# FFN output accumulation: the shared Strassen-Winograd block is added by the Vector engine straight from PSUM, replacing the Scalar-engine copies and GpSimd adds

A Trainium2 kernel in raw Bass, reviewed for correctness before it was run.

## The reference

~~~python
import math
import jax, jax.numpy as jnp
from jax import lax
import numpy as np
D_MODEL = 1024
BATCH = 1
SEQ = 1024
DEPTH = 1
DEC_BATCH = 8
DEC_SEQ = 8
PAST_LEN = 8192
PAGE_SIZE = 128
H_A = 4
DK_A = D_MODEL // 16
DV_A = D_MODEL // 8
GATE_RANK = 16
GATE_NORM = 16.0
H_B = 4
DK_B = D_MODEL // 8
DV_B = D_MODEL // 8
D_FF = -(-8 * D_MODEL // (3 * 256)) * 256
CHUNK = 32
EPS = 1e-6
SPLIT_SIZES = (H_A * DK_A, H_A * DK_A, H_A * DV_A, H_A * DV_A, GATE_RANK,
               H_B * DK_B, H_B * DK_B, H_B * DV_B, H_B * DV_B)
D_IN = sum(SPLIT_SIZES)
kernel_name = "hymba_gla_hgrn2_step"
def rmsnorm(x, g):
    xf = x.astype(jnp.float32)
    y = xf * lax.rsqrt(jnp.mean(xf * xf, axis=-1, keepdims=True) + EPS) * g.astype(jnp.float32)
    return y.astype(x.dtype)
def head_rmsnorm(o, g):
    return o * lax.rsqrt(jnp.mean(o * o, axis=-1, keepdims=True) + EPS) * g.astype(jnp.float32)
def chunk_gated_linear(q, k, v, log_a, s0):
    B, T, H, K = q.shape
    n = -(-T // CHUNK)
    pad = n * CHUNK - T
    f32 = jnp.float32
    q, k, v, log_a = (t.astype(f32) for t in (q, k, v, log_a))
    if pad:
        pw = ((0, 0), (0, pad), (0, 0), (0, 0))
        q, k, v, log_a = (jnp.pad(t, pw) for t in (q, k, v, log_a))
    def to_chunks(t):
        return t.reshape(B, n, CHUNK, H, t.shape[-1]).transpose(1, 0, 3, 2, 4)
    qc, kc, vc = to_chunks(q), to_chunks(k), to_chunks(v)
    bc = jnp.cumsum(to_chunks(log_a), axis=3)
    mask = jnp.tril(jnp.ones((CHUNK, CHUNK), dtype=bool))
    def step(S, xs):
        qi, ki, vi, bi = xs
        q_in = qi * jnp.exp(bi)
        k_in = ki * jnp.exp(-bi)
        att = jnp.where(mask, jnp.einsum('bhtk,bhsk->bhts', q_in, k_in), 0.0)
        o = jnp.einsum('bhtk,bhkv->bhtv', q_in, S) + jnp.einsum('bhts,bhsv->bhtv', att, vi)
        b_last = bi[:, :, -1:, :]
        S = jnp.exp(b_last[:, :, 0, :])[..., None] * S + jnp.einsum(
            'bhsk,bhsv->bhkv', ki * jnp.exp(b_last - bi), vi)
        return S, o
    S, o = lax.scan(step, s0.astype(f32), (qc, kc, vc, bc))
    o = o.transpose(1, 0, 3, 2, 4).reshape(B, n * CHUNK, H, -1)[:, :T]
    return o, S
def mixer(h, s_gla, s_hgrn, w_in, w_a2, b_a, lb, onorm_a, onorm_b, w_o):
    B, T, _ = h.shape
    idx, acc = [], 0
    for s in SPLIT_SIZES[:-1]:
        acc += s
        idx.append(acc)
    p = h @ w_in
    qa, ka, va, ga, lra, qb, fb, ib, gb = jnp.split(p.astype(jnp.float32), idx, axis=-1)
    qa = qa.reshape(B, T, H_A, DK_A) * (DK_A ** -0.5)
    ka = ka.reshape(B, T, H_A, DK_A)
    va = va.reshape(B, T, H_A, DV_A)
    log_alpha = jax.nn.log_sigmoid(lra @ w_a2.astype(jnp.float32) + b_a.astype(jnp.float32)) / GATE_NORM
    log_alpha = log_alpha.reshape(B, T, H_A, DK_A)
    oa, sa = chunk_gated_linear(qa, ka, va, log_alpha, s_gla)
    oa = head_rmsnorm(oa, onorm_a) * jax.nn.silu(ga.reshape(B, T, H_A, DV_A))
    qb = jax.nn.silu(qb.reshape(B, T, H_B, DK_B))
    f = lb + (1.0 - lb) * jax.nn.sigmoid(fb.reshape(B, T, H_B, DK_B))
    kb = 1.0 - f
    ib = ib.reshape(B, T, H_B, DV_B)
    ob, sb = chunk_gated_linear(qb, kb, ib, jnp.log(f), s_hgrn)
    ob = head_rmsnorm(ob, onorm_b) * jax.nn.silu(gb.reshape(B, T, H_B, DV_B))
    o = jnp.concatenate([oa.reshape(B, T, H_A * DV_A), ob.reshape(B, T, H_B * DV_B)], axis=-1)
    return o.astype(h.dtype) @ w_o, sa, sb
def swiglu(h, w1, w3, w2):
    return (jax.nn.silu(h @ w1) * (h @ w3)) @ w2
def trunk(x, s_gla, s_hgrn, norm_mix, w_in, w_a2, b_a, lb_all, onorm_a, onorm_b, w_o,
          norm_ffn, w1, w3, w2, norm_final):
    sa_list, sb_list = [], []
    for l in range(DEPTH):
        lb = lb_all[l].reshape(H_B, DK_B)
        m, sa, sb = mixer(rmsnorm(x, norm_mix[l]), s_gla[l], s_hgrn[l], w_in[l], w_a2[l], b_a[l],
                          lb, onorm_a[l], onorm_b[l], w_o[l])
        x = x + m
        x = x + swiglu(rmsnorm(x, norm_ffn[l]), w1[l], w3[l], w2[l])
        sa_list.append(sa)
        sb_list.append(sb)
    return rmsnorm(x, norm_final), jnp.stack(sa_list), jnp.stack(sb_list)
def setup_inputs(seed: int = 0) -> dict:
    key = jax.random.key(seed)
    ks = jax.random.split(key, 20)
    f32 = jnp.float32
    nrm = lambda k, shape, s: jax.random.normal(k, shape, f32) * s
    return {
        "x_prompt": nrm(ks[0], (BATCH, SEQ, D_MODEL), 1.0),
        "x_sample": nrm(ks[1], (DEC_BATCH, DEC_SEQ, D_MODEL), 1.0),
        "state_gla": nrm(ks[2], (DEPTH, DEC_BATCH, H_A, DK_A, DV_A), 2.0),
        "state_hgrn": nrm(ks[3], (DEPTH, DEC_BATCH, H_B, DK_B, DV_B), 0.5),
        "norm_mix": 1.0 + nrm(ks[4], (DEPTH, D_MODEL), 0.02),
        "w_in": nrm(ks[5], (DEPTH, D_MODEL, D_IN), D_MODEL ** -0.5),
        "w_a2": nrm(ks[6], (DEPTH, GATE_RANK, H_A * DK_A), GATE_RANK ** -0.5),
        "b_a": nrm(ks[7], (DEPTH, H_A * DK_A), 0.01),
        "lb_param": nrm(ks[8], (DEPTH + 1, H_B * DK_B), 1.0),
        "onorm_a": 1.0 + nrm(ks[9], (DEPTH, DV_A), 0.02),
        "onorm_b": 1.0 + nrm(ks[10], (DEPTH, DV_B), 0.02),
        "w_o": nrm(ks[11], (DEPTH, D_MODEL, D_MODEL), D_MODEL ** -0.5),
        "norm_ffn": 1.0 + nrm(ks[12], (DEPTH, D_MODEL), 0.02),
        "w1": nrm(ks[13], (DEPTH, D_MODEL, D_FF), D_MODEL ** -0.5),
        "w3": nrm(ks[14], (DEPTH, D_MODEL, D_FF), D_MODEL ** -0.5),
        "w2": nrm(ks[15], (DEPTH, D_FF, D_MODEL), D_FF ** -0.5),
        "norm_final": 1.0 + nrm(ks[16], (D_MODEL,), 0.02),
    }
def reference(x_prompt, x_sample, state_gla, state_hgrn, norm_mix, w_in, w_a2, b_a, lb_param,
              onorm_a, onorm_b, w_o, norm_ffn, w1, w3, w2, norm_final):
    lb_all = jnp.cumsum(jax.nn.softmax(lb_param.astype(jnp.float32), axis=0), axis=0)
    zeros_a = jnp.zeros((DEPTH, BATCH, H_A, DK_A, DV_A), jnp.float32)
    zeros_b = jnp.zeros((DEPTH, BATCH, H_B, DK_B, DV_B), jnp.float32)
    weights = (norm_mix, w_in, w_a2, b_a, lb_all, onorm_a, onorm_b, w_o, norm_ffn, w1, w3, w2, norm_final)
    y_prompt, sa_p, sb_p = trunk(x_prompt, zeros_a, zeros_b, *weights)
    y_sample, sa_s, sb_s = trunk(x_sample, state_gla, state_hgrn, *weights)
    return (y_prompt, y_sample, sa_p, sb_p, sa_s, sb_s)
_drawn_inputs = setup_inputs
def setup_inputs(seed=0):
    import zlib
    import numpy as np
    out = dict(_drawn_inputs(seed))
    spreads = {}
    factors = {'b_a': 8.0, 'onorm_a': 6.138, 'onorm_b': 6.118, 'norm_ffn': 4.385, 'norm_final': 2.863}
    for name, (base, spread) in spreads.items():
        noise = np.random.default_rng([zlib.crc32(name.encode()), seed]).standard_normal(out[name].shape)
        drawn = base * np.exp(spread * noise) if base else spread * noise
        out[name] = __import__('jax').numpy.asarray(drawn.astype(out[name].dtype))
    for name, factor in factors.items():
        out[name] = (out[name] * factor).astype(out[name].dtype)
    return out
~~~

## The kernel before

This version passed the check below.

Parts that the change does not touch are left out, as marked.

~~~python
from contextlib import ExitStack
import concourse.bass as bass
from concourse import mybir
F32 = mybir.dt.float32
F32R = mybir.dt.float32r
U32 = mybir.dt.uint32
ACT = mybir.ActivationFunctionType
ALU = mybir.AluOpType
P = 128
D = 1024
KT_D = D // P
SEQ = 1024
HALF = 512
SB, ST = 8, 8
NS = SB * ST
NTOK = SEQ + NS
HA, KA = 4, 64
HB = 4
NH = HA + HB
NH_0 = NH - 2
V = 128
RANK = 16
RANK2 = 2 * RANK
SLOTS = HA // 2 + HB
DFF = 2816
GROUPS = DFF // 256
CH = 32
SC = 128
NSC = HALF // SC
NCH = SC // CH
EPS = 1e-6
GATE_NORM = 16.0
A_UNITS, V_UNITS, G_UNITS, O_UNITS = 6, 4, 4, 4
L_UNIT = A_UNITS
L_SIZE = KT_D * RANK2
# ... lines 36 to 38 left out
HALF_UNITS = O0_UNIT + O_UNITS
F0_UNIT = 2 * HALF_UNITS
A_TILES = 2 * (A_UNITS + G_UNITS)
QT, KTL, GT = 0, SLOTS, 2 * SLOTS
FT = KTL + HA // 2
C_ID, C_ONE, C_CAUSAL = 0, 128, 256
C_M32 = 384
C_SMASK = C_M32 + SLOTS * SC
C_BMASK = C_SMASK + NS
C_ALL = C_BMASK + SB
C_M8 = C_ALL
C_STORED = C_M8 + SLOTS * NS
V_GMIX, V_GFFN, V_BA, V_LB, V_ONA, V_ONB, V_ALL = 0, 8, 16, 18, 26, 27, 28
PLACE = [4, 5, 6, 7, 0, 1, 2, 3, 8]
FF_CHUNKS = [(0, 384), (384, 384), (768, 320)]
def half_tiles(h):
    tiles = [(PLACE[4 * h + j], P, j * P) for j in range(4)]
    return tiles + [(8, NS, HALF)] if h == 0 else tiles
FINAL_TILES = [3, 0, 4, 1, 5, 2, 8, 7, 6]
PAIRS = [(0, 3), (1, 4), (2, 5), (6, 7)]
A11, A12, S3, A22, S1, S2, S4 = range(7)
B11, B21, B22, T1, T2, T3, T4 = range(7)
A21 = S1
PRODUCTS = [(A11, B11), (S1, T1), (S3, T3), (S2, T2), (A12, B21), (A22, T4), (S4, B22)]
ADDED = [(0, 0, 0), (1, 1, 0), (2, 0, 1), (4, 0, 0), (5, 1, 0), (6, 0, 1)]
PAIR_PE, PAIR_DVE, PAIR_ACT = 7, 6, 4
Y_PE, Y_DVE, Y_ACT = 4 * PAIR_PE + 2, 4 * PAIR_DVE + 2, 4 * PAIR_ACT
MAIN, REST = slice(0, 384), slice(384, 512)
ORDER = [0, 2, 4, 5, 1, 3, 6, 7]
A_PLACES = [(g, at, ORDER[4 * g + at]) for at in (0, 1) for g in (0, 1)]
B_PLACES = [(g, at, ORDER[4 * g + at]) for g in (0, 1) for at in (2, 3)]
S_ORDER = [4, 5, 2, 3, 0, 1]
S_PLACES = [[0, 2, 1, 3], [4, 5, 6, 7]]
G_COLS = [[(0, 256), (256, 256 + NS)], [(0, HALF)]]
G_PIECES = [[(2, 4, 2, 2), (0, 3, 2, 4), (0, 3, 2, 4), (0, 3, 1, 0)],
            [(1, 1, 1, 2), (0, 1, 1, 2), (0, 1, 1, 2), (0, 2, 1, 0)]]
V_BANKS = [[(4, 5, 6, 7, 2), (0, 1, 3, 2, 7)], [(0, 1, 2, 6), (4, 5, 0, 1)]]
Z_BANKS = [(3, 1), (3, 7)]
# ... lines 77 to 100 left out
def build(nc, x_prompt, x_sample, state_gla, state_hgrn, wstream_a, wstream_l, wstream_b, wstream_f,
          consts, pvec, w_a2, norm_final,
          y_prompt, y_sample, new_gla_p, new_hgrn_p, new_gla_s, new_hgrn_s):
    with ExitStack() as ctx:
        def sem(name):
            return ctx.enter_context(nc.semaphore(name))
        def tensor(scope, name, shape, dt=F32):
            return scope.enter_context(nc.sbuf_tensor(name, shape, dt))
# ... lines 109 to 188 left out
        sq_p = b_flat.rearrange("p (s b w) -> p s b w", s=SLOTS, b=SB)
        sq_in, sk_out = (x.rearrange("p s b w -> p (s b) w")[:, :, 0:ST] for x in (sq_p, sk_p[:]))
        k_place = [p_main[:, c, KTL + 2:KTL + 6, :] for c in range(NSC)]
        s_att = k_place[0].rearrange("p a t -> p (a t)").rearrange("p (n t) -> p n t", n=NH)
        ps = ctx.enter_context(nc.psum_tensor("ps", [P, 8, 512], F32))
        raw_one = p_main[:, NSC - 1].rearrange("p a t -> p (a t)")[:, 0:2048]
        y_copy = con[:, 0:1024].rearrange("p (s t) -> p s t", s=2)
        s_all = con[:, 1024:1024 + 3 * NS].rearrange("p (k t) -> p k t", k=3)
        nf = raw0[:, 0:D]
        y_junk = raw0[:, D:2 * D]
        y_fold = w_all[0:NS, 0:D]
        ident = con[:, C_ID:C_ID + P]
        ones = con[:, C_ONE:C_ONE + P]
        causal = con[:, C_CAUSAL:C_CAUSAL + P].bitcast(U32)
        m32 = con[:, C_M32:C_M32 + SLOTS * SC]
        m8 = p_samp[:, GT:GT + SLOTS, :].rearrange("p a t -> p (a t)")
        smask = con[0:NS, C_SMASK:C_SMASK + NS].bitcast(U32)
        bmask = con[0:NS, C_BMASK:C_BMASK + SB]
        fq = [fac[:, j, :, 0:4] for j in range(2)]
        gk = [fac[:, j, :, 4:8] for j in range(2)]
# ... lines 209 to 263 left out
        fold_act, fold_dve = sem("sample_upper_copied"), sem("sample_folded")
        step_pe, silu_f, gm_done, gh_done, gl_done = (
            sem("ffn_step_done"), sem("ffn_silu"), sem("ffn_gated"), sem("ffn_g_hi"), sem("ffn_g_lo"))
        gc_done, gsh_done, gs_done = sem("ffn_g_sums"), sem("ffn_sample_hi"), sem("ffn_sample_lo")
        w1_used, t_done = sem("ffn_w1_used"), sem("ffn_w2_sums")
        gss_done = sem("ffn_sample_sum")
        xt_done, y_act, y_pool = sem("residuals_changed"), sem("ffn_out_copied"), sem("ffn_out_c22")
        post_pool, post_dve = sem("outputs_changed_back"), sem("last_outputs_changed_back")
        y_pe, y_dve = sem("ffn_out_done"), sem("ffn_out_added")
        sqf, lnf, rsf, yf_done = (
            sem("final_squares"), sem("final_ln_mean"), sem("final_rstd"), sem("final_y"))
        block = ctx.enter_context(nc.Block())
        def half(h, size=NS):
            return size if h == 0 else 0
        @block.sync
        def _(sp):
# ... lines 280 to 283 left out
            load_pair(0)
            sp.dma_start(con[:, 0:C_M32], consts[:, 0:C_M32]).then_inc(id_ld, 16)
            sp.dma_start(raw0[:], wstream_a[0]).then_inc(raw0_ld, 16)
            sp.dma_start(pv[:], pvec).then_inc(pv_ld, 16)
# ... lines 288 to 319 left out
            for h in range(2):
                u0 = h * HALF_UNITS
                for r in range(O0_UNIT):
# ... lines 323 to 325 left out
                    if u == 2:
                        sp.dma_start(con[:, C_M32:], consts[:, C_M32:C_ALL]).then_inc(c_ld, 16)
                        sp.dma_start(m8, consts[:, C_M8:]).then_inc(c_ld, 16)
                        for part in range(2):
# ... lines 330 to 379 left out
            with sp.Fori(1, GROUPS) as i:
                for part in range(3):
                    sp.wait_ge(lo_done, i * 3 + (F0_UNIT + part))
                    sp.dma_start(raw0[:], wstream_f[bass.ds(i * 3 + part, 1)].rearrange("u p c -> p (u c)")
                                 ).then_inc(raw0_ld, 16)
            sp.wait_ge(lo_done, GROUPS * 3 + F0_UNIT)
            sp.dma_start(nf, norm_final.partition_broadcast(P)).then_inc(nf_ld, 16)
            for n, t in enumerate(FINAL_TILES):
# ... lines 388 to 403 left out
        IN_HALVES = [0, V0_UNIT, HALF_UNITS + V0_UNIT]
# ... lines 405 to 421 left out
        N_STAGES = 4
# ... lines 423 to 427 left out
        def _(pool):
            nc.gpsimd.memset(eps_t, EPS).then_inc(eps_set, 1)
            nc.gpsimd.memset(fac[:], 1.0).then_inc(ones_fac, 1)
            nc.gpsimd.memset(state[:], 0.0).then_inc(zero_state, 1)
            for h in range(2):
                pool.wait_ge(lo_done, HALF_UNITS * h + L_UNIT + 1)
                s = slot_of(HALF_UNITS * h + L_UNIT)
                hi, lo = (w[s][:, 0:L_SIZE].rearrange("p (k n) -> p k n", k=KT_D)[:, :, RANK:RANK2]
                          for w in (whi, wlo))
                nc.gpsimd.tensor_copy(hi, lo).then_inc(paired, 1)
                pool.wait_ge(ev_v, HALF_UNITS * h + L_UNIT + 3)
                pool.wait_ge(ev_a, 2 + act_copies_before(HALF_UNITS * h + L_UNIT))
                parts = [p_main[:, :, 0:2, :]] + ([p_samp[:, 0:2, :]] if h == 0 else [])
                for part in parts:
                    last = nc.gpsimd.tensor_scalar(part, part, KA ** -0.5, None, ALU.mult)
                last.then_inc(qs_done, 1)
                pool.wait_ge(la_done, h + 1)
                nc.gpsimd.memset(att[:], 0.0).then_inc(zero_att, 1)
                def factors(C):
                    j = C % 2
                    pool.wait_ge(e1_done, 3 * (C + 1))
                    if C == 0:
                        pool.wait_ge(ones_fac, 1)
                    if C >= 2:
                        pool.wait_ge(st_done, C - 1)
                        pool.wait_ge(prep_done, C - 1)
                        pool.wait_ge(pool_k, C - 1)
                        pool.wait_ge(pool_q, C - 1)
                    nc.gpsimd.tensor_copy(fq[j][:, :, 1:2], ech[j][:, :, 0:1])
                    nc.gpsimd.tensor_tensor(fq[j][:, :, 2:3], ech[j][:, :, 0:1], ech[j][:, :, 1:2], ALU.mult)
                    nc.gpsimd.tensor_copy(gk[j][:, :, 2:3], ech[j][:, :, 3:4])
                    nc.gpsimd.tensor_tensor(gk[j][:, :, 1:2], ech[j][:, :, 3:4], ech[j][:, :, 2:3], ALU.mult)
                    nc.gpsimd.tensor_copy(g64[j][:, :, 0:1], ech[j][:, :, 1:2])
                    nc.gpsimd.tensor_copy(f64[j][:, :, 1:2], ech[j][:, :, 2:3]).then_inc(fac_a, 1)
                    pool.wait_ge(fac_a, C + 1)
                    nc.gpsimd.tensor_tensor(fq[j][:, :, 3:4], fq[j][:, :, 2:3], ech[j][:, :, 2:3], ALU.mult)
                    nc.gpsimd.tensor_tensor(gk[j][:, :, 0:1], gk[j][:, :, 1:2], ech[j][:, :, 1:2], ALU.mult)
                    nc.gpsimd.tensor_tensor(dtot[j], fq[j][:, :, 2:3], gk[j][:, :, 1:2], ALU.mult).then_inc(fac_b, 1)
                def decay_k(C):
                    j = C % 2
                    pool.wait_ge(fac_b, C + 1)
                    pool.wait_ge(prep1_done, C + 1)
                    nc.gpsimd.tensor_tensor(
                        e_neg[h].rearrange("p s (c t) -> p s c t", c=NCH),
                        k_out[h].rearrange("p s (c t) -> p s c t", c=NCH),
                        gk[j].unsqueeze(3).broadcast_to((P, SLOTS, NCH, CH)), ALU.mult).then_inc(pool_k, 1)
                def decay_q(C):
                    c, j = C % NSC, C % 2
                    pool.wait_ge(fac_b, C + 1)
                    pool.wait_ge(att_pe, 2 * (C + 1))
                    q = p_main[:, c, QT:QT + SLOTS, :].rearrange("p s (c t) -> p s c t", c=NCH)
                    nc.gpsimd.tensor_tensor(
# ... lines 480 to 483 left out
                for c in range(NSC):
# ... lines 485 to 487 left out
                    if h == 0 and c == NSC - 1:
                        pool.wait_ge(on_dve, 4)
                        nc.gpsimd.memset(s_att, 0.0)
                        nc.gpsimd.memset(sq_p, 0.0).then_inc(s_zero, 1)
                    if c + 1 < NSC:
                        decay_k(C0 + c + 1)
                if h == 0:
                    pool.wait_ge(s_on, 1)
                    pool.wait_ge(sg_dve, 1)
                    nc.gpsimd.tensor_tensor(s_gate, p_samp[:, 0:NH, :],
                                            p_samp[:, GT:GT + NH, :], ALU.mult).then_inc(s_og, 1)
            pairs = [[x_res[:, PLACE[t], :] for t in pair] for pair in PAIRS]
            pool.wait_ge(xn_done, tiles_before(N_STAGES))
            for x1, x2 in pairs:
                nc.gpsimd.tensor_tensor(x2[:, 0:512], x2[:, 512:D], x2[:, 0:512], ALU.subtract).then_inc(xt_done, 1)
                nc.gpsimd.tensor_tensor(x1[:, 512:D], x2[:, 512:D], x1[:, 512:D], ALU.subtract).then_inc(xt_done, 1)
            def add_copies(i, p, at, first=False):
                x = pairs[p][1][:, 512:D]
                for m in range(4):
                    pool.wait_ge(y_act, i * Y_ACT + (at + m + 1))
                    if not (first and m == 0):
                        pool.wait_ge(y_pool, i * Y_ACT + (at + m))
                    nc.gpsimd.tensor_tensor(x, y_copy[:, m % 2, :], x, ALU.add).then_inc(y_pool, 1)
            def change_back(p):
                x1, x2 = pairs[p]
                end = GROUPS - 1
                pool.wait_ge(y_pool, end * Y_ACT + (p + 1) * PAIR_ACT)
                for m, x in enumerate((x2[:, 0:512], x1[:, 512:D])):
                    pool.wait_ge(y_dve, end * Y_DVE + p * PAIR_DVE + 5 + m)
                    nc.gpsimd.tensor_tensor(x, x2[:, 512:D], x, ALU.subtract).then_inc(post_pool, 1)
            def group(i, last=False, first=False):
                if not first:
                    add_copies(i, 3, 3 * PAIR_ACT - Y_ACT)
                for p in range(3):
                    add_copies(i, p, p * PAIR_ACT, first and p == 0)
                    if last:
                        change_back(p)
            group(0, first=True)
            with pool.Fori(1, GROUPS - 1) as i:
                group(i)
            group(GROUPS - 1, last=True)
            add_copies(GROUPS - 1, 3, 3 * PAIR_ACT)
        def turns_before(n):
            return sum(KT_D * bool(stage_parts(m)[0]) + bool(stage_parts(m)[1]) for m in range(n))
        def row_groups(n):
            main, samp = stage_parts(n)[:2]
            first = main[0][0]
            pieces = [(first, 2, P), (first + 2, 2, P)] if n == 0 else [(first, 4, P)]
            return pieces + ([(8, 1, NS)] if samp else [])
        def groups_before(n):
            return sum(len(row_groups(m)) for m in range(n))
        def first_tiles(group):
            main, samp = stage_parts(0)[:2]
            return (main + [samp])[2 * group:2 * group + 2]
        def sum_place(C, g, samp=False):
            if samp:
                return p_samp[:, KTL + 2:KTL + 6, :] if g == 0 else b_samp[:, 0:4, :]
# ... lines 545 to 553 left out
        def by_two(ap):
            return ap.rearrange("p (a b) t -> p a b t", a=2)
        def bank_of(pe_at, j):
            pair_at = pe_at % Y_PE - (2 if pe_at == 3 * PAIR_PE + 2 else 0)
            return 4 + (pair_at + j) % 4
# ... lines 559 to 561 left out
        def _(act):
# ... lines 563 to 582 left out
            def squares(n):
# ... lines 584 to 600 left out
                for m, (place, num, rows) in enumerate(row_groups(n)):
# ... lines 602 to 606 left out
                    inverse_root(ms[0:rows, place:place + num], rs[0:rows, place:place + num],
                                 lnms_done, groups_before(n) + m + 1, rs_done)
            def first_squares(group):
                tiles = first_tiles(group)
                for m, (place, rows, x, scratch) in enumerate(tiles):
                    if group == 0 and m == 0:
                        act.wait_ge(x0_ld, 16)
                    else:
                        act.wait_ge(x_ld[group], 16 * (1 if group == 0 else len(tiles)))
                    nc.scalar.activation(scratch, x, ACT.Square,
                                         accum_out=ms[0:rows, place:place + 1]).then_inc(sq_done, 1)
                place, num, rows = row_groups(0)[group]
                act.wait_ge(sq_done, 2 * group + num)
                inverse_root(ms[0:rows, place:place + num], rs[0:rows, place:place + num],
                             lnms_done, group + 1, rs_done)
# ... lines 622 to 680 left out
            def gate_tiles(h, c, at):
                last_q = len(G_COLS[h]) - 1
                for n in g_pieces(h, c, at):
# ... lines 684 to 700 left out
                    nc.scalar.activation(tile, tile, ACT.Exp, scale=-1.0).then_inc(gs_act, 1)
            def rstd(C, g, bank, count, ln_sem, rn_sem, width, samp=False):
                place = sum_place(C, g, samp)
                nc.scalar.activation(place, bank, ACT.Ln, scale=1.0 / V, bias=eps_t).then_inc(ln_sem, 1)
# ... lines 705 to 719 left out
            for h in range(2):
# ... lines 721 to 815 left out
                for c in range(NSC):
                    C = C0 + c
# ... lines 818 to 858 left out
                else:
# ... lines 860 to 880 left out
                    for g in range(2):
                        so = ps[:, 0, 4 * NS * g:4 * NS * (g + 1)].rearrange("p (n t) -> p n t", n=4)
                        nc.scalar.activation(s_tiles(g), by_two(so), ACT.Copy).then_inc(s_ocp, 1)
                        nc.scalar.activation(sum_place(0, g, True), so, ACT.Square).then_inc(s_osq, 1)
                if h == 0:
                    split_hi(u0 + O0_UNIT + 2)
# ... lines 887 to 906 left out
            def silu(i, st):
                act.wait_ge(step_pe, i * 6 + (st + 1))
                b, s = (A11, A12, A21, A22, slice(A11, A21 + 1, A21 - A11), slice(A12, A22 + 1, A22 - A12))[st], st % 2
                if st < 4:
                    nc.scalar.activation(g_all[:, b, MAIN], ps[:, 2 * s, MAIN], ACT.Silu).then_inc(silu_f, 1)
                else:
                    nc.scalar.activation(g_all[:, b, REST], ps[:, 2 * s, 0:256].rearrange("p (b t) -> p b t", b=2), ACT.Silu)
                    nc.scalar.activation(s_all[:, s, :], ps[:, 2 * s, 256:256 + NS], ACT.Silu).then_inc(silu_f, 1)
            def copies(i, act_at, pe_at, first=False, products=range(4)):
                for j in products:
                    act.wait_ge(y_pe, i * Y_PE + (pe_at + j + 1))
                    if not (first and j < 2):
                        act.wait_ge(y_pool, i * Y_ACT + (act_at + j - 1))
                    nc.scalar.activation(y_copy[:, j % 2, :], ps[:, bank_of(pe_at, j), :], ACT.Copy).then_inc(y_act, 1)
            def blocks_hi(i, st):
                if st < 2:
                    act.wait_ge(gm_done, i * 6 + (st + 3))
                else:
                    act.wait_ge(gc_done, i * 8 + {2: 1, 3: 4, 5: 8}[st])
                first, end, cols = {0: (A11, A12, MAIN), 1: (A12, S3, MAIN), 2: (S3, A22, MAIN),
                                    3: (A22, 7, MAIN), 5: (0, 7, REST)}[st]
                nc.scalar.activation(g_hi[:, first:end, cols], g_all[:, first:end, cols], ACT.Copy).then_inc(gh_done, 1)
            def split_w2(i):
# ... lines 930 to 932 left out
                nc.scalar.activation(w2_hi[:, B21:T1, :].rearrange("p b n -> p (b n)"), raw0[:, 1024:2048], ACT.Copy)
                nc.scalar.activation(w2_hi[:, T1:7, :], w2_all[:, T1:7, :], ACT.Copy).then_inc(hi_done, 1)
            def split_w1(i):
                act.wait_ge(raw0_ld, i * 48 + 16 * (F0_UNIT + 3))
# ... lines 937 to 942 left out
            def ffn_group(i, first=False, last=False):
                for st in range(5):
                    if st or not first:
                        silu(i, st)
                    if st < 4:
                        blocks_hi(i, st)
                    if st == 1:
                        if not first:
                            copies(i, 3 * PAIR_ACT - Y_ACT, 3 * PAIR_PE - Y_PE)
                        split_w2(i)
                copies(i, 0, 0, first)
                if not last:
                    split_w1(i)
                    silu(i, 5)
                    for p in (1, 2):
                        copies(i, p * PAIR_ACT, p * PAIR_PE)
                    split_w3(i)
                    blocks_hi(i, 5)
                else:
                    copies(i, PAIR_ACT, PAIR_PE)
                    silu(i, 5)
                    blocks_hi(i, 5)
            act.wait_ge(raw0_ld, 16 * (F0_UNIT + 1))
            act.wait_ge(used, F0_UNIT)
            nc.scalar.activation(whi[1][:], raw0[:], ACT.Copy).then_inc(hi_done, 1)
            squares(3)
            silu(0, 0)
            for k in range(KT_D + 1):
                turned_hi(3, k)
            ffn_group(0, first=True)
            with act.Fori(1, GROUPS - 1) as i:
                ffn_group(i)
            ffn_group(GROUPS - 1, last=True)
            act.preload_act_table_set("natural_log_exp_and_others")
            end = GROUPS - 1
            for n, t in enumerate(FINAL_TILES):
                rows = P if t < 8 else NS
                if n < 4:
                    copies(end, 2 * PAIR_ACT, 2 * PAIR_PE, products=[n])
                elif n < 6:
                    copies(end, 3 * PAIR_ACT, 3 * PAIR_PE + 2, products=[2 * n - 8, 2 * n - 7])
                if n < 6:
                    act.wait_ge(post_pool, n + 1)
                elif t == 8:
                    act.wait_ge(y_dve, end * Y_DVE + 3 * PAIR_DVE + 2)
                    fold(y_fold)
                    act.wait_ge(fold_dve, 2)
                elif n == 7:
                    act.wait_ge(post_dve, 1)
                if n:
# ... lines 993 to 1007 left out
        def _(dve):
            def split_lo(u):
# ... lines 1010 to 1018 left out
                nc.vector.tensor_tensor(wlo[s][:, first:size], raw_of(u)[:, first:size],
                                        whi[s][:, first:size].bitcast(F32), ALU.subtract).then_inc(lo_done, 1)
            def scale(n, group=0):
                parts = [stage_parts(n)[0], [stage_parts(n)[1]]][group]
                dve.wait_ge(rs_done, groups_before(n) + group + 1)
                for place, rows, x, scratch in parts:
                    nc.vector.tensor_scalar(scratch, x, rs[0:rows, place:place + 1], None,
                                            ALU.mult).then_inc(xn_done, 1)
            def first_scale(group):
                dve.wait_ge(rs_done, group + 1)
                for place, rows, x, scratch in first_tiles(group):
                    nc.vector.tensor_scalar(scratch, x, rs[0:rows, place:place + 1], None,
# ... lines 1031 to 1056 left out
            def fold(count, scratch):
                dve.wait_ge(fold_act, count)
                nc.vector.tensor_tensor(x_res[0:NS, 8, :], x_res[0:NS, 8, :], scratch, ALU.add).then_inc(fold_dve, 1)
            def first_out_lo(h):
                dve.wait_ge(oh0_act, h + 1)
# ... lines 1062 to 1176 left out
            for h in range(2):
# ... lines 1178 to 1194 left out
                if h == 0:
# ... lines 1196 to 1213 left out
                    dve.wait_ge(lb_e, 1)
                    nc.vector.tensor_tensor(lbw[:, 2, :], lbw[:, 0, :], lbw[:, 1, :], ALU.add).then_inc(lb_v, 1)
                    dve.wait_ge(lb_v, 2)
                    nc.vector.reciprocal(lbw[:, 2, :], lbw[:, 2, :]).then_inc(lb_v, 1)
                    dve.wait_ge(lb_v, 3)
                    nc.vector.tensor_tensor(lb, lbw[:, 0, :], lbw[:, 2, :], ALU.mult).then_inc(lb_v, 1)
                    dve.wait_ge(lb_v, 4)
                    nc.vector.tensor_scalar(omlb, lb, -1.0, 1.0, ALU.mult, ALU.add).then_inc(lb_v, 1)
                    dve.wait_ge(lb_v, 5)
                    evacuate(0, 1)
# ... lines 1224 to 1280 left out
                def cumsum(c):
                    if c < NSC:
                        b = b_main[:, c].rearrange("p s t -> p (s t)")
                        nc.vector.tensor_tensor_scan(b, m32, b, 0.0, ALU.mult, ALU.add).then_inc(b_done, 1)
                    else:
                        b = b_samp[:].rearrange("p s t -> p (s t)")
                        nc.vector.tensor_tensor_scan(b, m8, b, 0.0, ALU.mult, ALU.add).then_inc(s_b, 1)
                dve.wait_ge(c_ld, 64)
                dve.wait_ge(lnf_done, 2 if h == 0 else 3)
# ... lines 1290 to 1307 left out
                for c in range(NSC):
                    C = C0 + c
# ... lines 1310 to 1449 left out
            dve.sem_inc(gm_done, 2)
            def add(out, a, b, op, done):
                nc.vector.tensor_tensor(out, a, b, op).then_inc(done, 1)
            def blocks_lo(i, first, end, cols, hi):
# ... lines 1454 to 1496 left out
            def w2_sums(i):
# ... lines 1498 to 1501 left out
                dve.wait_ge(t_done, i * 4 + 1)
                add(w2_all[:, T2, :], b22, w2_all[:, T1, :], ALU.subtract, t_done)
                dve.wait_ge(t_done, i * 4 + 3)
                add(w2_all[:, T4, :], w2_all[:, T2, :], b21, ALU.subtract, t_done)
            def w2_lows(i):
                dve.wait_ge(hi_done, i * 3 + (F0_UNIT + 3))
                hi = w2_hi[:].bitcast(F32)
                nc.vector.tensor_tensor(w2_lo[:, B11, :], raw0[:, 0:512], hi[:, B11, :], ALU.subtract)
                nc.vector.tensor_tensor(w2_lo[:, B21:T1, :], raw0[:, 1024:2048].rearrange("p (b n) -> p b n", b=2),
                                        hi[:, B21:T1, :], ALU.subtract)
                nc.vector.tensor_tensor(w2_lo[:, T1:7, :], w2_all[:, T1:7, :], hi[:, T1:7, :],
                                        ALU.subtract).then_inc(lo_done, 1)
            def add_pair(i, p, pe_at, dve_at, act_at):
                tiles = [x_res[:, PLACE[t], :] for t in PAIRS[p]]
                for m, (j, e, q) in enumerate(ADDED):
                    if m < 3:
                        dve.wait_ge(y_act, i * Y_ACT + (act_at + j + 1))
                    else:
                        dve.wait_ge(y_pe, i * Y_PE + (pe_at + j + 1))
                        dve.wait_ge(y_dve, i * Y_DVE + (dve_at + m - 2))
                    x = tiles[e][:, 512 * q:512 * (q + 1)]
                    nc.vector.tensor_tensor(x, ps[:, bank_of(pe_at, j), :], x, ALU.add).then_inc(y_dve, 1)
            def add_sample(i, pe_at, banks):
                for q in range(2):
                    dve.wait_ge(y_pe, i * Y_PE + (pe_at + q + 1))
                    x = x_res[:, 8, 512 * q:512 * (q + 1)]
                    nc.vector.tensor_tensor(x, ps[:, banks[q], :], x, ALU.add).then_inc(y_dve, 1)
            def final_norm(n):
                t = FINAL_TILES[n]
                rows = P if t < 8 else NS
                dve.wait_ge(rsf, n + 1)
                for a, b in ([(0, D)] if n < 8 else [(0, 512), (512, D)]):
                    x = x_res[0:rows, PLACE[t], a:b]
                    nc.vector.scalar_tensor_tensor(out=x, in0=x, scalar=rs[0:rows, t:t + 1], in1=nf[0:rows, a:b],
                                                   op0=ALU.mult, op1=ALU.mult).then_inc(yf_done, 1)
            def add_rest(i):
                add_pair(i, 3, 3 * PAIR_PE - Y_PE, 3 * PAIR_DVE - Y_DVE, 3 * PAIR_ACT - Y_ACT)
                add_sample(i, 4 * PAIR_PE - Y_PE, (4, 5))
            def second_part(i):
                w2_sums(i)
                gate_step(i, 2)
                w2_lows(i)
                gate_step(i, 3)
                gate_step(i, 4)
                add_pair(i, 0, 0, 0, 0)
            def next_weights(i):
                lo_of(0, raw0, i * 3 + (F0_UNIT + 4))
                for p in (1, 2):
                    add_pair(i, p, p * PAIR_PE, p * PAIR_DVE, p * PAIR_ACT)
                lo_of(1, raw0, i * 3 + (F0_UNIT + 5))
                gate_step(i, 5)
            lo_of(1, raw0, F0_UNIT + 2)
            fold(1, raw1[0:NS, D:2 * D])
            nc.vector.memset(x_res[NS:P, 8, :], 0.0)
            scale(3)
# ... lines 1557 to 1560 left out
            gate_step(0, 1)
            dve.wait_ge(xt_done, 8)
            second_part(0)
            next_weights(0)
            with dve.Fori(1, GROUPS - 1) as i:
# ... lines 1566 to 1569 left out
                next_weights(i)
            end = GROUPS - 1
            gate_step(end, 0)
            gate_step(end, 1)
            add_rest(end)
            second_part(end)
            add_pair(end, 1, PAIR_PE, PAIR_DVE, PAIR_ACT)
            gate_step(end, 5)
            dve.wait_ge(nf_ld, 16)
            final_norm(0)
            add_pair(end, 2, 2 * PAIR_PE, 2 * PAIR_DVE, 2 * PAIR_ACT)
            final_norm(1)
            add_sample(end, 3 * PAIR_PE, (0, 1))
            final_norm(2)
            add_pair(end, 3, 3 * PAIR_PE + 2, 3 * PAIR_DVE + 2, 3 * PAIR_ACT)
            dve.wait_ge(y_pool, GROUPS * Y_ACT)
            x1, x2 = (x_res[:, PLACE[t], :] for t in PAIRS[3])
            for n, (x, q) in enumerate(((x2, 0), (x1, 1))):
                x = x[:, 512 * q:512 * (q + 1)]
                dve.wait_ge(y_dve, end * Y_DVE + 3 * PAIR_DVE + 2 + 5 + n)
                nc.vector.tensor_tensor(x, x2[:, 512:1024], x, ALU.subtract).then_inc(post_dve, 1)
            for n in (3, 4, 5):
                final_norm(n)
            fold(2, y_fold)
            for n in (6, 7):
                final_norm(n)
            dve.wait_ge(sqf, 10)
            nc.vector.tensor_tensor(ms[:, 6:7], ms[:, 6:7], ms2, ALU.add).then_inc(ms_dve, 1)
            final_norm(8)
        @block.tensor
        def _(pe):
# ... lines 1601 to 1639 left out
            for h in range(2):
# ... lines 1641 to 1742 left out
                for p in range(2):
                    nc.tensor.matmul(ps[:, Z_BANKS[h][p], :], wa2[:, p * P:(p + 1) * P], lr_t[h][:, 0:HALF],
                                     start=True, stop=True).then_inc(z_pe, 1)
                token_major(V0_UNIT + 1)
                if h == 0:
# ... lines 1748 to 1784 left out
                def sums(C):
                    for g in range(2):
                        pe.wait_ge(osq_act, 2 * C + g + 1)
                        nc.tensor.matmul(ps[:, g, :].rearrange("p (n t) -> p n t", n=4), ones,
                                         sum_place(C, g), start=True, stop=True).then_inc(ss_pe, 1)
                def o_tile(r, t):
                    u = u0 + O0_UNIT + r
# ... lines 1792 to 1832 left out
                for c in range(NSC):
                    C = C0 + c
# ... lines 1835 to 2061 left out
                    if st == 0:
                        pe.wait_ge(lo_done, i * 3 + (F0_UNIT + 1))
                    w1_step(st)
                    if st == 0:
                        pe.wait_ge(lo_done, i * 3 + (F0_UNIT + 2))
                    w3_step(st)
            def pair(i, p, pe_at, dve_at, act_at, ahead=None, first=False):
                a = slice(p * P, (p + 1) * P)
                def read(by_dve, by_act, dve_from, act_from):
                    if by_dve:
                        pe.wait_ge(y_dve, i * Y_DVE + (dve_from + by_dve))
                    if by_act:
                        pe.wait_ge(y_act, i * Y_ACT + (act_from + by_act))
                for j, (s, t) in enumerate(PRODUCTS):
                    if j >= 4:
                        read(j - 3, 0, dve_at, act_at)
                    elif ahead:
                        read(*((0, 4), (4, 0), (5, 0), (6, 0))[j], *ahead)
                    elif j == 0 and not first:
                        pe.wait_ge(y_dve, i * Y_DVE)
                        pe.wait_ge(y_act, i * Y_ACT)
                    three(ps[:, bank_of(pe_at, j), :], g_hi[:, s, a], g_lo[:, s, a], w2_hi[:, t, :], w2_lo[:, t, :],
                          True, True).then_inc(y_pe, 1)
            def sample_outputs(i, banks, ahead):
                x = [v.rearrange("p e t -> p (e t)") for v in (g_samp[:, 0], g_samp[:, 1], g_sum[:])]
                def product(q, k, t, start):
                    return both(ps[:, banks[q], :], x[k], w2_hi[:, t, :], w2_lo[:, t, :], start, not start)
                if ahead:
                    pe.wait_ge(y_act, i * Y_ACT + (ahead[1] + 4))
                product(0, 0, B11, True)
                product(0, 1, B21, False).then_inc(y_pe, 1)
                if ahead:
                    pe.wait_ge(y_dve, i * Y_DVE + (ahead[0] + 4))
                product(1, 2, B22, True)
                product(1, 0, T3, False).then_inc(y_pe, 1)
            def rest(i):
                at = (3 * PAIR_DVE - Y_DVE, 3 * PAIR_ACT - Y_ACT)
                pe.wait_ge(gl_done, i * 3)
                pair(i, 3, 3 * PAIR_PE - Y_PE, *at, ahead=(2 * PAIR_DVE - Y_DVE, 2 * PAIR_ACT - Y_ACT))
                pe.wait_ge(gs_done, i)
                sample_outputs(i, (4, 5), at)
            def first_pair(i, first=False):
                pe.wait_ge(lo_done, i * 3 + (F0_UNIT + 3))
                pe.wait_ge(gl_done, i * 3 + 2)
                pair(i, 0, 0, 0, 0, first=first)
            def next_pair(i, p):
                pair(i, p, p * PAIR_PE, p * PAIR_DVE, p * PAIR_ACT, ahead=((p - 1) * PAIR_DVE, (p - 1) * PAIR_ACT))
            pe.wait_ge(lo_done, F0_UNIT + 1)
            pe.wait_ge(ev_v, F0_UNIT + 1)
            pe.wait_ge(tl_done, turns_before(3))
            w1_step(0)
            w1_step(1)
            pe.wait_ge(lo_done, F0_UNIT + 2)
# ... lines 2115 to 2142 left out
            hidden(end, [5])
            next_pair(end, 2)
            pe.wait_ge(gm_done, end * 6 + 8)
            pe.wait_ge(gs_done, end + 1)
            sample_outputs(end, (0, 1), None)
            pe.wait_ge(gl_done, end * 3 + 3)
            pair(end, 3, 3 * PAIR_PE + 2, 3 * PAIR_DVE + 2, 3 * PAIR_ACT, ahead=(2 * PAIR_DVE, 2 * PAIR_ACT))
def _layout(inputs):
    import numpy as np
    f = {k: np.asarray(v) for k, v in inputs.items()}
    w_in = f["w_in"][0]
    starts = np.cumsum([0, HA * KA, HA * KA, HA * V, HA * V, RANK, HB * P, HB * P, HB * V])
    qa, ka, va, ga, lra, qb, fb, ib, gb = (int(s) for s in starts)
# ... lines 2156 to 2178 left out
    consts[:, C_M32:C_M32 + SLOTS * SC] = np.tile(pos % CH != 0, SLOTS)
    tok = np.arange(NS)
    consts[:, C_M8:C_M8 + SLOTS * NS] = np.tile(tok % ST != 0, SLOTS)
# ... lines 2182 to 2196 left out
_OUTS = [("y_prompt", (SEQ, D)), ("y_sample", (NS, D)),
         ("new_gla_p", (HA, KA, V)), ("new_hgrn_p", (HB, P, V)),
         ("new_gla_s", (SB, HA, KA, V)), ("new_hgrn_s", (SB, HB, P, V))]
def kernel(**inputs):
# ... lines 2201 to 2204 left out
    args = [nc.dram_tensor(f"in_{k}", a.shape, mybir.dt.from_np(a.dtype), kind="ExternalInput").ap()
            for k, a in arrays.items()]
    args += [nc.dram_tensor(f"out_{k}", s, F32, kind="ExternalOutput").ap() for k, s in _OUTS]
# ... lines 2208 to 2213 left out
~~~

## The change

The down projection forms seven block products per pair of token tiles, and four of them also belong in the block kept in `x2[:, 512:D]`. Until now ScalarE copied those four to SBUF and GpSimd added them. The change lets VectorE read each product bank and do all ten additions, reorders `PRODUCTS` so banks free up in order, and removes `y_copy`, `y_act` and `y_pool`. GpSimd keeps only the change of basis before the FFN and the change back for the first three pairs.

~~~diff
--- before.py
+++ after.py
@@ -58,12 +58,13 @@
 PAIRS = [(0, 3), (1, 4), (2, 5), (6, 7)]
 A11, A12, S3, A22, S1, S2, S4 = range(7)
 B11, B21, B22, T1, T2, T3, T4 = range(7)
 A21 = S1
-PRODUCTS = [(A11, B11), (S1, T1), (S3, T3), (S2, T2), (A12, B21), (A22, T4), (S4, B22)]
-ADDED = [(0, 0, 0), (1, 1, 0), (2, 0, 1), (4, 0, 0), (5, 1, 0), (6, 0, 1)]
-PAIR_PE, PAIR_DVE, PAIR_ACT = 7, 6, 4
-Y_PE, Y_DVE, Y_ACT = 4 * PAIR_PE + 2, 4 * PAIR_DVE + 2, 4 * PAIR_ACT
+PRODUCTS = [(A11, B11), (S1, T1), (S3, T3), (A12, B21), (S2, T2), (A22, T4), (S4, B22)]
+ADDED = [(0, 0, 0, 0), (0, 1, 1, 0), (1, 1, 0, 0), (1, 1, 1, 2), (2, 0, 1, 0), (2, 1, 1, 4), (3, 0, 0, 1),
+         (4, 1, 1, 6), (5, 1, 0, 3), (6, 0, 1, 5)]
+PAIR_PE, PAIR_DVE = 7, 10
+Y_PE, Y_DVE = 4 * PAIR_PE + 2, 4 * PAIR_DVE + 2
 MAIN, REST = slice(0, 384), slice(384, 512)
 ORDER = [0, 2, 4, 5, 1, 3, 6, 7]
 A_PLACES = [(g, at, ORDER[4 * g + at]) for at in (0, 1) for g in (0, 1)]
 B_PLACES = [(g, at, ORDER[4 * g + at]) for g in (0, 1) for at in (2, 3)]
@@ -191,9 +192,8 @@
         k_place = [p_main[:, c, KTL + 2:KTL + 6, :] for c in range(NSC)]
         s_att = k_place[0].rearrange("p a t -> p (a t)").rearrange("p (n t) -> p n t", n=NH)
         ps = ctx.enter_context(nc.psum_tensor("ps", [P, 8, 512], F32))
         raw_one = p_main[:, NSC - 1].rearrange("p a t -> p (a t)")[:, 0:2048]
-        y_copy = con[:, 0:1024].rearrange("p (s t) -> p s t", s=2)
         s_all = con[:, 1024:1024 + 3 * NS].rearrange("p (k t) -> p k t", k=3)
         nf = raw0[:, 0:D]
         y_junk = raw0[:, D:2 * D]
         y_fold = w_all[0:NS, 0:D]
@@ -266,9 +266,9 @@
             sem("ffn_step_done"), sem("ffn_silu"), sem("ffn_gated"), sem("ffn_g_hi"), sem("ffn_g_lo"))
         gc_done, gsh_done, gs_done = sem("ffn_g_sums"), sem("ffn_sample_hi"), sem("ffn_sample_lo")
         w1_used, t_done = sem("ffn_w1_used"), sem("ffn_w2_sums")
         gss_done = sem("ffn_sample_sum")
-        xt_done, y_act, y_pool = sem("residuals_changed"), sem("ffn_out_copied"), sem("ffn_out_c22")
+        xt_done = sem("residuals_changed")
         post_pool, post_dve = sem("outputs_changed_back"), sem("last_outputs_changed_back")
         y_pe, y_dve = sem("ffn_out_done"), sem("ffn_out_added")
         sqf, lnf, rsf, yf_done = (
             sem("final_squares"), sem("final_ln_mean"), sem("final_rstd"), sem("final_y"))
@@ -500,34 +500,16 @@
             pool.wait_ge(xn_done, tiles_before(N_STAGES))
             for x1, x2 in pairs:
                 nc.gpsimd.tensor_tensor(x2[:, 0:512], x2[:, 512:D], x2[:, 0:512], ALU.subtract).then_inc(xt_done, 1)
                 nc.gpsimd.tensor_tensor(x1[:, 512:D], x2[:, 512:D], x1[:, 512:D], ALU.subtract).then_inc(xt_done, 1)
-            def add_copies(i, p, at, first=False):
-                x = pairs[p][1][:, 512:D]
-                for m in range(4):
-                    pool.wait_ge(y_act, i * Y_ACT + (at + m + 1))
-                    if not (first and m == 0):
-                        pool.wait_ge(y_pool, i * Y_ACT + (at + m))
-                    nc.gpsimd.tensor_tensor(x, y_copy[:, m % 2, :], x, ALU.add).then_inc(y_pool, 1)
             def change_back(p):
                 x1, x2 = pairs[p]
                 end = GROUPS - 1
-                pool.wait_ge(y_pool, end * Y_ACT + (p + 1) * PAIR_ACT)
                 for m, x in enumerate((x2[:, 0:512], x1[:, 512:D])):
-                    pool.wait_ge(y_dve, end * Y_DVE + p * PAIR_DVE + 5 + m)
+                    pool.wait_ge(y_dve, end * Y_DVE + p * PAIR_DVE + 9 + m)
                     nc.gpsimd.tensor_tensor(x, x2[:, 512:D], x, ALU.subtract).then_inc(post_pool, 1)
-            def group(i, last=False, first=False):
-                if not first:
-                    add_copies(i, 3, 3 * PAIR_ACT - Y_ACT)
-                for p in range(3):
-                    add_copies(i, p, p * PAIR_ACT, first and p == 0)
-                    if last:
-                        change_back(p)
-            group(0, first=True)
-            with pool.Fori(1, GROUPS - 1) as i:
-                group(i)
-            group(GROUPS - 1, last=True)
-            add_copies(GROUPS - 1, 3, 3 * PAIR_ACT)
+            for p in range(3):
+                change_back(p)
         def turns_before(n):
             return sum(KT_D * bool(stage_parts(m)[0]) + bool(stage_parts(m)[1]) for m in range(n))
         def row_groups(n):
             main, samp = stage_parts(n)[:2]
@@ -911,14 +893,8 @@
                     nc.scalar.activation(g_all[:, b, MAIN], ps[:, 2 * s, MAIN], ACT.Silu).then_inc(silu_f, 1)
                 else:
                     nc.scalar.activation(g_all[:, b, REST], ps[:, 2 * s, 0:256].rearrange("p (b t) -> p b t", b=2), ACT.Silu)
                     nc.scalar.activation(s_all[:, s, :], ps[:, 2 * s, 256:256 + NS], ACT.Silu).then_inc(silu_f, 1)
-            def copies(i, act_at, pe_at, first=False, products=range(4)):
-                for j in products:
-                    act.wait_ge(y_pe, i * Y_PE + (pe_at + j + 1))
-                    if not (first and j < 2):
-                        act.wait_ge(y_pool, i * Y_ACT + (act_at + j - 1))
-                    nc.scalar.activation(y_copy[:, j % 2, :], ps[:, bank_of(pe_at, j), :], ACT.Copy).then_inc(y_act, 1)
             def blocks_hi(i, st):
                 if st < 2:
                     act.wait_ge(gm_done, i * 6 + (st + 3))
                 else:
@@ -946,21 +922,15 @@
                         silu(i, st)
                     if st < 4:
                         blocks_hi(i, st)
                     if st == 1:
-                        if not first:
-                            copies(i, 3 * PAIR_ACT - Y_ACT, 3 * PAIR_PE - Y_PE)
                         split_w2(i)
-                copies(i, 0, 0, first)
                 if not last:
                     split_w1(i)
                     silu(i, 5)
-                    for p in (1, 2):
-                        copies(i, p * PAIR_ACT, p * PAIR_PE)
                     split_w3(i)
                     blocks_hi(i, 5)
                 else:
-                    copies(i, PAIR_ACT, PAIR_PE)
                     silu(i, 5)
                     blocks_hi(i, 5)
             act.wait_ge(raw0_ld, 16 * (F0_UNIT + 1))
             act.wait_ge(used, F0_UNIT)
@@ -976,12 +946,8 @@
             act.preload_act_table_set("natural_log_exp_and_others")
             end = GROUPS - 1
             for n, t in enumerate(FINAL_TILES):
                 rows = P if t < 8 else NS
-                if n < 4:
-                    copies(end, 2 * PAIR_ACT, 2 * PAIR_PE, products=[n])
-                elif n < 6:
-                    copies(end, 3 * PAIR_ACT, 3 * PAIR_PE + 2, products=[2 * n - 8, 2 * n - 7])
                 if n < 6:
                     act.wait_ge(post_pool, n + 1)
                 elif t == 8:
                     act.wait_ge(y_dve, end * Y_DVE + 3 * PAIR_DVE + 2)
@@ -1510,16 +1476,14 @@
                 nc.vector.tensor_tensor(w2_lo[:, B21:T1, :], raw0[:, 1024:2048].rearrange("p (b n) -> p b n", b=2),
                                         hi[:, B21:T1, :], ALU.subtract)
                 nc.vector.tensor_tensor(w2_lo[:, T1:7, :], w2_all[:, T1:7, :], hi[:, T1:7, :],
                                         ALU.subtract).then_inc(lo_done, 1)
-            def add_pair(i, p, pe_at, dve_at, act_at):
+            def add_pair(i, p, pe_at, dve_at):
                 tiles = [x_res[:, PLACE[t], :] for t in PAIRS[p]]
-                for m, (j, e, q) in enumerate(ADDED):
-                    if m < 3:
-                        dve.wait_ge(y_act, i * Y_ACT + (act_at + j + 1))
-                    else:
-                        dve.wait_ge(y_pe, i * Y_PE + (pe_at + j + 1))
-                        dve.wait_ge(y_dve, i * Y_DVE + (dve_at + m - 2))
+                for j, e, q, dep in ADDED:
+                    dve.wait_ge(y_pe, i * Y_PE + (pe_at + j + 1))
+                    if dep:
+                        dve.wait_ge(y_dve, i * Y_DVE + (dve_at + dep))
                     x = tiles[e][:, 512 * q:512 * (q + 1)]
                     nc.vector.tensor_tensor(x, ps[:, bank_of(pe_at, j), :], x, ALU.add).then_inc(y_dve, 1)
             def add_sample(i, pe_at, banks):
                 for q in range(2):
@@ -1534,21 +1498,21 @@
                     x = x_res[0:rows, PLACE[t], a:b]
                     nc.vector.scalar_tensor_tensor(out=x, in0=x, scalar=rs[0:rows, t:t + 1], in1=nf[0:rows, a:b],
                                                    op0=ALU.mult, op1=ALU.mult).then_inc(yf_done, 1)
             def add_rest(i):
-                add_pair(i, 3, 3 * PAIR_PE - Y_PE, 3 * PAIR_DVE - Y_DVE, 3 * PAIR_ACT - Y_ACT)
+                add_pair(i, 3, 3 * PAIR_PE - Y_PE, 3 * PAIR_DVE - Y_DVE)
                 add_sample(i, 4 * PAIR_PE - Y_PE, (4, 5))
             def second_part(i):
                 w2_sums(i)
                 gate_step(i, 2)
                 w2_lows(i)
                 gate_step(i, 3)
                 gate_step(i, 4)
-                add_pair(i, 0, 0, 0, 0)
+                add_pair(i, 0, 0, 0)
             def next_weights(i):
                 lo_of(0, raw0, i * 3 + (F0_UNIT + 4))
                 for p in (1, 2):
-                    add_pair(i, p, p * PAIR_PE, p * PAIR_DVE, p * PAIR_ACT)
+                    add_pair(i, p, p * PAIR_PE, p * PAIR_DVE)
                 lo_of(1, raw0, i * 3 + (F0_UNIT + 5))
                 gate_step(i, 5)
             lo_of(1, raw0, F0_UNIT + 2)
             fold(1, raw1[0:NS, D:2 * D])
@@ -1572,22 +1536,21 @@
             gate_step(end, 0)
             gate_step(end, 1)
             add_rest(end)
             second_part(end)
-            add_pair(end, 1, PAIR_PE, PAIR_DVE, PAIR_ACT)
+            add_pair(end, 1, PAIR_PE, PAIR_DVE)
             gate_step(end, 5)
             dve.wait_ge(nf_ld, 16)
             final_norm(0)
-            add_pair(end, 2, 2 * PAIR_PE, 2 * PAIR_DVE, 2 * PAIR_ACT)
+            add_pair(end, 2, 2 * PAIR_PE, 2 * PAIR_DVE)
             final_norm(1)
             add_sample(end, 3 * PAIR_PE, (0, 1))
             final_norm(2)
-            add_pair(end, 3, 3 * PAIR_PE + 2, 3 * PAIR_DVE + 2, 3 * PAIR_ACT)
-            dve.wait_ge(y_pool, GROUPS * Y_ACT)
+            add_pair(end, 3, 3 * PAIR_PE + 2, 3 * PAIR_DVE + 2)
             x1, x2 = (x_res[:, PLACE[t], :] for t in PAIRS[3])
             for n, (x, q) in enumerate(((x2, 0), (x1, 1))):
                 x = x[:, 512 * q:512 * (q + 1)]
-                dve.wait_ge(y_dve, end * Y_DVE + 3 * PAIR_DVE + 2 + 5 + n)
+                dve.wait_ge(y_dve, end * Y_DVE + 3 * PAIR_DVE + 2 + 9 + n)
                 nc.vector.tensor_tensor(x, x2[:, 512:1024], x, ALU.subtract).then_inc(post_dve, 1)
             for n in (3, 4, 5):
                 final_norm(n)
             fold(2, y_fold)
@@ -2064,49 +2027,43 @@
                     w1_step(st)
                     if st == 0:
                         pe.wait_ge(lo_done, i * 3 + (F0_UNIT + 2))
                     w3_step(st)
-            def pair(i, p, pe_at, dve_at, act_at, ahead=None, first=False):
+            def pair(i, p, pe_at, dve_at, ahead=None, first=False):
                 a = slice(p * P, (p + 1) * P)
-                def read(by_dve, by_act, dve_from, act_from):
-                    if by_dve:
-                        pe.wait_ge(y_dve, i * Y_DVE + (dve_from + by_dve))
-                    if by_act:
-                        pe.wait_ge(y_act, i * Y_ACT + (act_from + by_act))
                 for j, (s, t) in enumerate(PRODUCTS):
                     if j >= 4:
-                        read(j - 3, 0, dve_at, act_at)
-                    elif ahead:
-                        read(*((0, 4), (4, 0), (5, 0), (6, 0))[j], *ahead)
+                        pe.wait_ge(y_dve, i * Y_DVE + (dve_at + (2, 4, 6)[j - 4]))
+                    elif ahead is not None:
+                        pe.wait_ge(y_dve, i * Y_DVE + (ahead + (7, 8, 9, 10)[j]))
                     elif j == 0 and not first:
                         pe.wait_ge(y_dve, i * Y_DVE)
-                        pe.wait_ge(y_act, i * Y_ACT)
                     three(ps[:, bank_of(pe_at, j), :], g_hi[:, s, a], g_lo[:, s, a], w2_hi[:, t, :], w2_lo[:, t, :],
                           True, True).then_inc(y_pe, 1)
             def sample_outputs(i, banks, ahead):
                 x = [v.rearrange("p e t -> p (e t)") for v in (g_samp[:, 0], g_samp[:, 1], g_sum[:])]
                 def product(q, k, t, start):
                     return both(ps[:, banks[q], :], x[k], w2_hi[:, t, :], w2_lo[:, t, :], start, not start)
-                if ahead:
-                    pe.wait_ge(y_act, i * Y_ACT + (ahead[1] + 4))
+                if ahead is not None:
+                    pe.wait_ge(y_dve, i * Y_DVE + (ahead + 7))
                 product(0, 0, B11, True)
                 product(0, 1, B21, False).then_inc(y_pe, 1)
-                if ahead:
-                    pe.wait_ge(y_dve, i * Y_DVE + (ahead[0] + 4))
+                if ahead is not None:
+                    pe.wait_ge(y_dve, i * Y_DVE + (ahead + 8))
                 product(1, 2, B22, True)
                 product(1, 0, T3, False).then_inc(y_pe, 1)
             def rest(i):
-                at = (3 * PAIR_DVE - Y_DVE, 3 * PAIR_ACT - Y_ACT)
+                at = 3 * PAIR_DVE - Y_DVE
                 pe.wait_ge(gl_done, i * 3)
-                pair(i, 3, 3 * PAIR_PE - Y_PE, *at, ahead=(2 * PAIR_DVE - Y_DVE, 2 * PAIR_ACT - Y_ACT))
+                pair(i, 3, 3 * PAIR_PE - Y_PE, at, ahead=2 * PAIR_DVE - Y_DVE)
                 pe.wait_ge(gs_done, i)
                 sample_outputs(i, (4, 5), at)
             def first_pair(i, first=False):
                 pe.wait_ge(lo_done, i * 3 + (F0_UNIT + 3))
                 pe.wait_ge(gl_done, i * 3 + 2)
-                pair(i, 0, 0, 0, 0, first=first)
+                pair(i, 0, 0, 0, first=first)
             def next_pair(i, p):
-                pair(i, p, p * PAIR_PE, p * PAIR_DVE, p * PAIR_ACT, ahead=((p - 1) * PAIR_DVE, (p - 1) * PAIR_ACT))
+                pair(i, p, p * PAIR_PE, p * PAIR_DVE, ahead=(p - 1) * PAIR_DVE)
             pe.wait_ge(lo_done, F0_UNIT + 1)
             pe.wait_ge(ev_v, F0_UNIT + 1)
             pe.wait_ge(tl_done, turns_before(3))
             w1_step(0)
@@ -2145,9 +2102,9 @@
             pe.wait_ge(gm_done, end * 6 + 8)
             pe.wait_ge(gs_done, end + 1)
             sample_outputs(end, (0, 1), None)
             pe.wait_ge(gl_done, end * 3 + 3)
-            pair(end, 3, 3 * PAIR_PE + 2, 3 * PAIR_DVE + 2, 3 * PAIR_ACT, ahead=(2 * PAIR_DVE, 2 * PAIR_ACT))
+            pair(end, 3, 3 * PAIR_PE + 2, 3 * PAIR_DVE + 2, ahead=2 * PAIR_DVE)
 def _layout(inputs):
     import numpy as np
     f = {k: np.asarray(v) for k, v in inputs.items()}
     w_in = f["w_in"][0]
~~~

## The check

The check is the build for the chip, then a run in the instruction-level simulator with its race detector on. The run must end, and the outputs must be finite and agree with the reference within bounds. The ways it can end:

A. it passes
B. a data race: two accesses to the same memory (SBUF, PSUM or DRAM) that nothing orders, a PSUM bank conflict among them
C. a semaphore race: a wait that different increments can meet, or an increment or clear that is not ordered with a wait and can change what the wait sees
D. deadlock or hang: instructions wait on each other for ever, whether the build finds the cycle, the simulator stops, or the run times out
E. NaN or inf turns up in an output or on the way
F. wrong values: finite, but they differ from the reference by more than the check allows
G. a read of memory that was never written or still holds another tile's data, or an access out of bounds
H. the build refuses the kernel: no space, an operand or instruction that the hardware rules do not allow, or a check of the builder such as low-precision accumulation
I. the chip stops the program with an error

## The review, before the run

**Algebra.** The new `PRODUCTS` swaps entries 3 and 4.
- `ADDED` sends A11·B11 to (0,0) and (1,1), S1·T1 to (1,0) and (1,1), and S3·T3 to (0,1) and (1,1).
- A12·B21 goes to (0,0), S2·T2 to (1,1), A22·T4 to (1,0) and S4·B22 to (0,1).
- These are the same sums as before, and x2's second half is accumulated in the same order. Values should be unchanged.

**VectorE self-dependencies.** The deps 2, 4, 1, 6, 3, 5 each name the previous add into the same block. In group 0 they follow `dve.wait_ge(xt_done, 8)`. Safe.

**PSUM banks.**
- Within a pair, product 4 reuses product 0's bank after 2 adds, product 5 reuses product 1's after 4, and product 6 reuses product 2's after 6. This matches `(2, 4, 6)[j - 4]`.
- The next pair starts three banks on, so it reuses products 3, 4, 5, 6, whose adds are numbers 7, 8, 9, 10. This matches `(7, 8, 9, 10)[j]`.
- The sample outputs in banks 4 and 5 follow pair 3's adds 7 and 8. Safe.
- `ahead=0` for pair 1 is handled by `is not None`.

**Counts.** Y_DVE is 42.
- Ordinary groups run pairs at 0, 10, 20, 30 and the sample at 40.
- The last group runs the sample at 30..32 and pair 3 at 32..42, which agrees with every wait shown.
- The change-back waits of +9 and +10 cover the final adds to x2q0, x2q1 and x1q1.
- No circular wait appears. PE needs only adds whose products are already issued.

**ScalarE without its copies.** The old copies covered only products 0..3, so they could not have been the full protection. The wait lines inside the splits are not shown.

**The tail, least trusted.** `change_back(0)` issues two GpSimd instructions.
- The first writes `x2[:, 0:512]` and raises `post_pool` to 1.
- The second computes `x1[:, 512:D]` and still reads `x2[:, 512:D]`. It raises `post_pool` to 2.
- x2 of pair 0 is tile 3, which is `FINAL_TILES[0]`.

For n = 0, ScalarE waits `post_pool >= 1`, takes squares and raises `rsf` to 1. DVE's `final_norm(0)` waits only `rsf >= 1` and overwrites all 1024 columns of tile 3 in place. That includes the half which the second GpSimd instruction reads. Nothing shown makes DVE or ScalarE wait for `post_pool` 2 first.

The rsqrt cannot be deferred to the next iteration. At n = 6 ScalarE waits `fold_dve >= 2`, while DVE needs `rsf` 6 before `fold(2, y_fold)`, so a deferred version would already have hung.

The old code had this edge indirectly. At n = 0, `copies(end, 2 * PAIR_ACT, ...)` waited for `y_pool` at `end * 16 + 7`. GpSimd reaches that inside `add_copies` for pair 1, after both instructions of `change_back(0)`.

Tile 4 (n = 2) was covered the same way, by `y_pool` at +9. Tile 5 (n = 4) was covered by `dve.wait_ge(y_pool, GROUPS * Y_ACT)`. All of these are gone. `final_norm(2)` now knows only `post_pool` 3 and `final_norm(4)` only 5, while the reads they must follow signal 4 and 6.

In time, GpSimd probably finishes long before the norm, since DVE adds another pair first. Values would then be right. A detector that goes by ordering should still report the GpSimd read against the VectorE write of `x_res`.

Chances: A 13%, B 78%, C 1%, D 3%, E 0.5%, F 2%, G 1%, H 1%, I 0.5%.

Forecast: B.

## The result

The version failed with a data race.

~~~text
RaceCondition: Single-core race (core 0)
WRITE(x_res) without proper synchronization with prior op READ(x_res) which is Pool instruction #116, but this WRITE is only synchronized with Pool instructions through #115.
Prior Instruction I-464 :  PL TensorTensor wait:S[ffn_out_added]>=430 out=[dt.float32@x_res_set+4608:[[9216, 128], [1, 512]]] in=[dt.float32@x_res_set+7680:[[9216, 128], [1, 512]], dt.float32@x_res_set+4608:[[9216, 128], [1, 512]]] op=AluOpType.subtract  update:S[outputs_changed_back]++1
Current Instruction I-2994 : DVE TensorScalarPtr wait:S[final_rstd]>=1 out=[dt.float32@x_res_set+7168:[[9216, 128], [1, 1024]]] in=[dt.float32@x_res_set+7168:[[9216, 128], [1, 1024]], dt.float32@small_set+12:[[88, 128], [1, 1]], dt.float32@raw0_set:[[2048, 128], [1, 1024]]] op0=AluOpType.mult reverse0=False op1=AluOpType.mult reverse1=False apply_transpose=False is_tensor_scalar_addr=False is_scalar_tensor_tensor=True is_tensor_tensor_scan=False negate_second_output=False  update:S[final_y]++1
~~~

## The repair

A later version passed the same check. Against the failing version:

~~~diff
--- before.py
+++ after.py
@@ -942,19 +942,19 @@
             ffn_group(0, first=True)
             with act.Fori(1, GROUPS - 1) as i:
                 ffn_group(i)
             ffn_group(GROUPS - 1, last=True)
             act.preload_act_table_set("natural_log_exp_and_others")
             end = GROUPS - 1
             for n, t in enumerate(FINAL_TILES):
                 rows = P if t < 8 else NS
                 if n < 6:
-                    act.wait_ge(post_pool, n + 1)
+                    act.wait_ge(post_pool, n // 2 * 2 + 2)
                 elif t == 8:
                     act.wait_ge(y_dve, end * Y_DVE + 3 * PAIR_DVE + 2)
                     fold(y_fold)
                     act.wait_ge(fold_dve, 2)
                 elif n == 7:
                     act.wait_ge(post_dve, 1)
                 if n:
                     act.wait_ge(sqf, n)
                 if n < 8:
~~~

## Why

**The fault.** `change_back(p)` issues two GpSimd subtractions for a pair (x1, x2). The first writes `x2[:, 0:512]`. The second writes `x1[:, 512:D]` and still reads `x2[:, 512:D]`. Each raises `post_pool` by 1. For n below 6, ScalarE's closing loop admits tile `FINAL_TILES[n]` with `act.wait_ge(post_pool, n + 1)`. For n = 0 that covers the first subtraction only, and the tile is x2 of pair 0, which the second subtraction still reads.

**Decoding the message.**
- `GROUPS` is 2816 // 256 = 11, so `end` is 10, and `Y_DVE` is 4 * 10 + 2 = 42.
- The prior instruction waits for `ffn_out_added` >= 430 = 10 * 42 + 0 * 10 + 9 + 1. That is p = 0, m = 1, the second subtraction of `change_back(0)`.
- It reads at offset 7680 = 7 * 1024 + 512. Place 7 holds tile 3, so this is the second half of x2. It writes at 4608 = 4 * 1024 + 512, the second half of tile 0.
- The current instruction waits for `final_rstd` >= 1 and writes 1024 columns from 7168 = 7 * 1024. That is `final_norm(0)`, which normalises all of tile 3 in place.

**The missing order.** DVE reaches `final_norm(0)` knowing `rsf` 1. ScalarE raised that after `post_pool` 1, which carries GpSimd's progress through #115. The read is in #116. DVE's own earlier adds do not help: those of pair 0 come before #116, those of pair 1 wait only on `y_pe` and `y_dve`, and neither say anything of its completion.

**Why the earlier version passed with the same `n + 1`.** At n = 0 the removed `copies(end, 2 * PAIR_ACT, 2 * PAIR_PE, products=[n])` waited for `y_pool` at `end * 16 + 7`. GpSimd reaches that in the adds of pair 1, after both parts of `change_back(0)`. At n = 2 the wait was at +9, after `change_back(1)`. For n = 4 the removed `dve.wait_ge(y_pool, GROUPS * Y_ACT)` stood before `final_norm(4)`. These waits were there for `y_copy` and the shared block, but they also carried the order that the in-place norm needed.

**The repair.** One line changes: `act.wait_ge(post_pool, n // 2 * 2 + 2)`. The waits for n = 0 to 5 become 2, 2, 4, 4, 6, 6. Only n = 0, 2 and 4 differ from before, and those are the x2 tiles. Both subtractions of a pair must now finish before ScalarE squares either tile, so `rsf` and the norm come after the read. This is a real order on the reading instruction, so it cures the race rather than hiding it.

It adds no cycle. Counts 2, 4 and 6 need `y_dve` 430, 440 and 450, which DVE reaches in its adds for pairs 0, 1 and 2. Those adds stand before `final_norm(0)`, `final_norm(0)` and `final_norm(1)` respectively.

The new `PRODUCTS`, `ADDED`, bank waits and counts are untouched by the repair and passed with it, so they have nothing to do with the fault.

**Not settled.** The tool reported only tile 3. The matching gaps for tiles 4 and 5 are read from the code. The values the failing version would have produced were not compared. The lines that take the squares and raise `rsf` are left out above, and their place is inferred from the message.

## On a chip

The hazard is real on a chip: the Trainium skill's page "Trainium Architecture — The Big Picture" says that engines run in parallel and synchronise only through semaphores, so if `final_norm(0)` overtook the GpSimd read, the second half of tile 0 would be computed from normalised values of tile 3. DVE has ten more adds and a gate step between releasing the subtraction and that norm, so the overlap may seldom happen; no chip run is shown.

## The review in hindsight

The review named the failing pair of instructions and the right letter. The deciding step was to ask what the second subtraction of `change_back(0)` still reads, and to set that against what the consumer knows: "DVE's `final_norm(0)` waits only `rsf >= 1` and overwrites all 1024 columns of tile 3 in place." The message confirms it item by item: the wait of 430, the read at 7680 and the write from 7168.

The second good step was to work out why the old code was safe, through `y_pool` at `end * 16 + 7`, +9 and the final `GROUPS * Y_ACT` wait. That showed that the deleted lines had carried the edge, so the unchanged `n + 1` wait did not vouch for the new version.

It also closed the hidden possibility that the reciprocal root was deferred by an iteration, by showing that `fold_dve` and `rsf` would then have locked. The repair keeps the loop's shape and raises only the count, which agrees. No real flaw stands out.

## What to carry to other kernels

When a change deletes a chain of copies and its semaphores, list every wait that goes with it and ask which other orders each one carried, beyond the buffer it was written for. A count that covers the tile's last write need not cover its last read.
